# A change to a kernel

A Trainium2 kernel in Tile. Each change is traced through the code before it is run; then its result is given, and at the end why.

## The inputs

From the reference program:

~~~python
D_MODEL = 2048
BATCH = 1
SEQ = 256
DEPTH = 2
D_MIX = D_MODEL
EPS = 1e-6
SWA_HEAD_DIM = 64
SWA_HEADS = D_MIX // 2 // SWA_HEAD_DIM
SWA_KV_HEADS = 4
SWA_GROUP = SWA_HEADS // SWA_KV_HEADS
SWA_WIDTH = SWA_HEADS * SWA_HEAD_DIM
SWA_KV_WIDTH = SWA_KV_HEADS * SWA_HEAD_DIM
WINDOW = 128
ROT_DIM = SWA_HEAD_DIM // 4
ROPE_THETA = 500000.0
SG_WIDTH = D_MIX // 4
SG_GROUPS = 8
SG_GROUP_DIM = SG_WIDTH // SG_GROUPS
SG_CHUNK = 128
GLA_HEADS = 4
GLA_WIDTH = D_MIX // 4
GLA_DV = GLA_WIDTH // GLA_HEADS
GLA_DK = GLA_DV // 2
GLA_KEY_WIDTH = GLA_HEADS * GLA_DK
GLA_GATE_RANK = 16
GLA_GATE_TAU = 16.0
GLA_CHUNK = 64
IN_SIZES = (SWA_WIDTH, SWA_KV_WIDTH, SWA_KV_WIDTH,
            SG_WIDTH, SG_WIDTH,
            GLA_KEY_WIDTH, GLA_KEY_WIDTH, GLA_WIDTH,
            GLA_GATE_RANK,
            D_MIX)
IN_PROJ_WIDTH = SWA_WIDTH + 2 * SWA_KV_WIDTH + 2 * SG_WIDTH + 2 * GLA_KEY_WIDTH + GLA_WIDTH + GLA_GATE_RANK + D_MIX
CHUNK = 64
Q_BLOCK = 128
HA = 8
HB = 4
def setup_inputs(seed=0):
    out = dict(first_inputs(seed))
    for name, value in second_inputs(seed + 1).items():
        if name != "x":
            out[name + "_2"] = value
    return out
def setup_inputs(seed=0):
    import zlib
    import numpy as np
    out = dict(_drawn_inputs(seed))
    spreads = {}
    factors = {'swa_sinks': 7.861,
     'sg_ln_g': 6.328,
     'sg_ln_b': 8.0,
     'gla_b_gate': 3.141,
     'gla_norm_g': 2.973,
     'attn_norm_2': 3.655,
     'q_a_norm_2': 8.0,
     'kv_a_norm_2': 8.0,
     'lambda_q1_2': 7.929,
     'lambda_q2_2': 3.064,
     'lambda_k2_2': 3.648,
     'diff_subln_2': 5.616,
     'rel_bias_2': 7.268,
     'final_norm_2': 2.797}
    for name, (base, spread) in spreads.items():
        noise = np.random.default_rng([zlib.crc32(name.encode()), seed]).standard_normal(out[name].shape)
        drawn = base * np.exp(spread * noise) if base else spread * noise
        out[name] = __import__('jax').numpy.asarray(drawn.astype(out[name].dtype))
    for name, factor in factors.items():
        out[name] = (out[name] * factor).astype(out[name].dtype)
    return out
~~~

## The kernel

This version passes the check below. Parts that the changes do not touch are left out, as marked.

~~~python
import itertools
import math
from contextlib import ExitStack
import numpy as np
import concourse.bass as bass
import concourse.tile as tile
from concourse import mybir
from concourse._compat import with_exitstack
F32 = mybir.dt.float32
F32R = mybir.dt.float32r
I32 = mybir.dt.int32
U32 = mybir.dt.uint32
AF = mybir.ActivationFunctionType
ALU = mybir.AluOpType
AX = mybir.AxisListType
PSUM = bass.MemoryType.PSUM
ADD, SUB, MUL, MAX, MIN = ALU.add, ALU.subtract, ALU.mult, ALU.max, ALU.min
P = 128
S = 256
D = 2048
KT = D // P
DEPTH = 2
N1 = DEPTH
N2 = DEPTH
EPS = 1e-6
NEG = -1e30
DFF = 4 * D
C_ID, C_REV, C_ONE = 0, 128, 256
C_INV = 384
C_MISC = C_INV + 8
C_SWA = C_MISC + 8
C_CS = C_SWA + 256
C_LEV = C_CS + 128
C_CUM = C_LEV + 6 * 128
C_TAIL = C_CUM + 128
C_GM = C_TAIL + 128
C_MASK = C_GM + 7 * 128
C_MREV = C_MASK + 256
C_ALIBI = C_MREV + 256
C_END = C_ALIBI + 1024
# ... lines 41 to 71 left out
    m[:, C_MASK + P:C_MASK + 2 * P] = np.where(k // 64 <= q // 64, 0.0, NEG)
    m[:, C_MREV + P:C_MREV + 2 * P] = np.where(k // 64 <= (127 - q) // 64, 0.0, NEG)
    kk = np.arange(S)[None, :]
    qq = (P + i)[:, None]
    for h in range(4):
        slope = 2.0 ** (-8.0 * (h + 1.0) / 4)
        m[:, C_ALIBI + h * S:C_ALIBI + (h + 1) * S] = np.where(
            kk // 64 <= qq // 64, -slope * np.abs(qq - kk), NEG)
    return m
@with_exitstack
def kernel_body(
    ctx: ExitStack, tc: tile.TileContext,
    x, c, positions, w_mod, b_mod, g_pre, g_post, w_in, w_out, swa_sinks, sg_w, sg_b, sg_ln_g,
    sg_ln_b, gla_w_gate_up, gla_b_gate, gla_norm_g, attn_norm_2, w_in_2, q_a_norm_2,
    kv_a_norm_2, w_uq_2, w_ukv_2, lambda_q1_2, lambda_k1_2, lambda_q2_2, lambda_k2_2,
    diff_subln_2, rel_rev_2, w_o_2, mlp_norm_2, w_up_2, w_down_2, final_norm_2, cst, out,
):
    nc = tc.nc
    V, A, PE, G = nc.vector, nc.scalar, nc.tensor, nc.gpsimd
    const = ctx.enter_context(tc.tile_pool(name="const", bufs=1))
    wp = ctx.enter_context(tc.tile_pool(name="wp", bufs=3))
    ring = ctx.enter_context(tc.tile_pool(name="ring", bufs=1))
    half = ctx.enter_context(tc.tile_pool(name="half", bufs=5))
    gacc = ctx.enter_context(tc.tile_pool(name="gacc", bufs=2))
    dr = ctx.enter_context(tc.tile_pool(name="dr", bufs=1, space=bass.MemoryType.DRAM))
    sm = ctx.enter_context(tc.tile_pool(name="sm", bufs=36))
    mm = ctx.enter_context(tc.tile_pool(name="mm", bufs=3, space=PSUM))
    aux = ctx.enter_context(tc.tile_pool(name="aux", bufs=4, space=PSUM))
    fin = ctx.enter_context(tc.tile_pool(name="fin", bufs=1, space=PSUM))
    uid = itertools.count()
    BUFS = {"act": 38, "pr": 6, "s": 4, "pT": 3, "y": 4, "k": 6}
    def tm(tag, shape=(P, 512), dt=F32):
        return ring.tile(list(shape), dt, tag=tag, bufs=BUFS[tag], name=f"{tag}{next(uid)}")
    def act_tile():
        return tm("act", (P, 2, S), F32R)
    def small(n=16):
        return sm.tile([P, 16], F32, tag="s", name=f"s{next(uid)}")[:, :n]
    def half_tile():
        return half.tile([P, S], F32, tag="h", name=f"h{next(uid)}")
    def gate_load(t, on):
        V.tensor_copy(out=t[0:1, 0:1], in_=on)
    def bank(pool=None, shape=(P, 512)):
        pool = pool or aux
        return pool.tile(list(shape), F32, tag="b", name=f"b{next(uid)}")
    C_RES = C_SWA
    cs = const.tile([P, C_RES], F32, name="cs")
    nc.sync.dma_start(out=cs, in_=cst[:, :C_RES])
    ident = cs[:, C_ID:C_ID + P]
    rev = cs[:, C_REV:C_REV + P]
    ones = cs[:, C_ONE:C_ONE + P]
    neghalf = cs[:, C_MISC:C_MISC + 1]
    junk = const.tile([P, 512], mybir.dt.bfloat16, name="junk")
    X = [[None] * 4 for _ in range(2)]
    def x_load(src, on=None):
        for n in range(4):
            for t in range(2):
                X[t][n] = tm("act")
                if on is not None:
                    gate_load(X[t][n], on)
                nc.sync.dma_start(out=X[t][n], in_=src[t * P:(t + 1) * P, n * 512:(n + 1) * 512])
    fm = const.tile([P, 3 * P], F32, name="fm")
    fmap = {}
    def fm_load(g, parts, on=None):
        st = tm("y")
        if on is not None:
            gate_load(st, on)
        n = 0
# ... lines 139 to 146 left out
        V.tensor_copy(out=fm[:, g * P:g * P + n], in_=pb[:, :n])
    def both(name, ap):
        return [(name, l) for l in range(DEPTH)], ap.rearrange("l (r p) -> (l r) p", p=P)
    fm_load(0, [(["c"], c.rearrange("l (r p) -> (l r) p", p=P))])
    def fill_fm(on):
        fm_load(1, [both("bmod", b_mod), both("gpre", g_pre)], on)
        fm_load(2, [both("gpost", g_post), both("an", attn_norm_2), both("mn", mlp_norm_2), both("qn", q_a_norm_2),
                    both("kvn", kv_a_norm_2)], on)
    def fv(name, k0=0, n=1):
        o = fmap[name] + k0
        return fm[:, o:o + n]
    sc = const.tile([P, KT], F32, name="sc")
    A.activation(out=sc, in_=fv("c", 0, KT), func=AF.Silu)
    sink_bc = const.tile([P, DEPTH, 16], F32, name="sink_bc")
    def gain_row(ap):
        o = const.tile([P, P], F32, tag="gain", name=f"gain{next(uid)}")
        nc.sync.dma_start(out=o, in_=ap.partition_broadcast(P))
        return o
    sgb = const.tile([P, DEPTH, 8], F32, name="sgb")
    def fill_vectors():
        nc.gpsimd.dma_start(out=sink_bc, in_=swa_sinks.partition_broadcast(P))
        for l in range(DEPTH):
            st = tm("y")
            nc.gpsimd.dma_start(out=st[:8, :P], in_=sg_b[l])
            pb = bank()
            PE.transpose(pb[:, :8], st[:8, :P], ident[:8, :8])
            V.tensor_copy(out=sgb[:, l, :], in_=pb[:, :8])
    lam_init = [0.8 - 0.6 * math.exp(-0.3 * l) for l in range(DEPTH)]
    neglam = const.tile([P, DEPTH], F32, name="neglam")
    def fill_lambda():
# ... lines 177 to 180 left out
        for i in range(2):
            V.tensor_tensor(out=lp[:, i], in0=lt[:, 2 * i], in1=lt[:, 2 * i + 1], op=MUL)
        ls = small(4)
        V.tensor_reduce(out=ls.rearrange("p (i l) -> p i l", i=2), in_=lp, axis=AX.X, op=ADD)
        le = small(4)
        A.activation(out=le, in_=ls, func=AF.Exp)
        V.tensor_tensor(out=neglam, in0=le[:, 2:4], in1=le[:, 0:2], op=SUB)
# ... lines 188 to 190 left out
    def copy(eng, out, in_):
        if eng is A:
            A.copy(out=out, in_=in_)
        else:
            V.tensor_copy(out=out, in_=in_)
    def rstd(ss, n, width):
        a = small(width)
        V.tensor_scalar(out=a, in0=ss, scalar1=1.0 / n, scalar2=EPS, op0=MUL, op1=ADD)
        r = small(width)
        G.tensor_tensor(out=r, in0=a, in1=neghalf.to_broadcast([P, width]), op=ALU.pow)
        return r
    def put(dst, ps, scale=None):
        hi, lo = dst[:, 0, :], dst[:, 1, :]
        if scale is None:
            A.copy(out=hi, in_=ps)
            V.tensor_tensor(out=lo, in0=ps, in1=hi.bitcast(F32), op=SUB)
        else:
            A.activation(out=hi, in_=ps, func=AF.Copy, scale=scale)
            V.scalar_tensor_tensor(out=lo, in0=ps, scalar=scale, in1=hi.bitcast(F32), op0=MUL, op1=SUB)
    def put_sb(dst, full):
        hi, lo = dst[:, 0, :], dst[:, 1, :]
        A.copy(out=hi, in_=full)
        V.tensor_tensor(out=lo, in0=full, in1=hi.bitcast(F32), op=SUB)
    def raw_tile(tag="raw"):
        return wp.tile([P, 1024], F32, tag=tag, bufs={"raw": 5, "rawm": 2}[tag], name=f"{tag}{next(uid)}")
    def split(src, n):
        hi = wp.tile([P, 1024], F32R, tag="hi", name=f"hi{next(uid)}")
        lo = wp.tile([P, 1024], F32R, tag="lo", name=f"lo{next(uid)}")
        A.copy(out=hi[:, :n], in_=src)
        V.tensor_tensor(out=lo[:, :n], in0=src, in1=hi[:, :n].bitcast(F32), op=SUB)
        return hi, lo
# ... lines 222 to 235 left out
    def three(ps, xa, xb, wh, wl, first, last):
        PE.matmul(ps, lhsT=xa, rhs=wh, start=first, stop=False)
        PE.matmul(ps, lhsT=xa, rhs=wl, start=False, stop=False)
        PE.matmul(ps, lhsT=xb, rhs=wh, start=False, stop=last)
    late = []
    AGE = 2
    def settle(age=0):
        while late and bg["n"] - late[0][0] >= age:
            late.pop(0)[1]()
    bg = {"work": iter(()), "rate": 0.0, "due": 0.0, "n": 0}
    def background(gens, rate):
        bg.update(work=itertools.chain(*gens), rate=rate, due=0.0)
    def pump():
        bg["n"] += 1
        settle(AGE)
        bg["due"] += bg["rate"]
        while bg["due"] >= 1.0:
            bg["due"] -= 1.0
            next(bg["work"], None)
    def drain():
        for _ in bg["work"]:
            pass
        settle()
# ... lines 259 to 274 left out
    def gemm(w, xT, units, chunks, evict, after_unit=None):
        for ci, (n0, n) in enumerate(chunks):
            ps = gemm_chunk(w, xT, units, n0, n, after_unit)
            for t in range(2):
                evict(ci, t, ps[t])
    def softmax(ps, nh, nk, bias, scale, sink=None, rd=None):
        w = nk if sink is None else nk + 1
        s = tm("s", (P, 516))[:, :nh * w].rearrange("p (h k) -> p h k", h=nh)
        if sink is not None:
            V.tensor_copy(out=s[:, :, nk:], in_=sink.unsqueeze(2))
        for sl, ap in bias:
            V.scalar_tensor_tensor(out=s[:, sl, :nk], in0=ps[:, sl, :], scalar=scale, in1=ap, op0=MUL, op1=ADD)
        nm = small(nh)
        V.tensor_reduce(out=nm, in_=s, axis=AX.X, op=MAX, negate=True)
        den = small(nh)
        for h in range(nh):
            A.activation(out=s[:, h, :], in_=s[:, h, :], func=AF.Exp, bias=nm[:, h:h + 1],
                         accum_out=den[:, h:h + 1])
        if rd is None:
            rd = small(nh)
        V.reciprocal(out=rd, in_=den)
        return s[:, :, :nk], rd
    def turn(srcs, eng, m=None, tag="k"):
        pb = bank()
        for j, a in enumerate(srcs):
            if m is None:
                PE.transpose(pb[:, j * P:(j + 1) * P], a, ident)
            else:
                PE.matmul(pb[:, j * P:(j + 1) * P], lhsT=a, rhs=m, start=True, stop=True)
        o = tm(tag)
        copy(eng, o[:, :len(srcs) * P], pb[:, :len(srcs) * P])
        return o
    def y_turn(dst, ytm):
        for jj in range(0, 4, 2):
            pb = bank(shape=(P, 2, S))
            for j in range(2):
                for t in range(2):
                    PE.transpose(pb[:, j, t * P:(t + 1) * P], ytm[t][:, (jj + j) * P:(jj + j + 1) * P], ident)
            for j in range(2):
                put(dst[jj + j], pb[:, j, :])
    ssx = {}
    def x_done(t, n):
        if n == 0:
            ssx[t] = small(4)
        j = junk
        A.activation(out=j, in_=X[t][n], func=AF.Square, accum_out=ssx[t][:, n:n + 1])
    def x_rstd(t):
        a = small(1)
        V.tensor_reduce(out=a, in_=ssx[t], axis=AX.X, op=ADD)
        return rstd(a, D, 1)
    rope = const.tile([P, 2, 2, 16], F32, name="rope")
    def pieces(v):
        o, rest = [], v
        for _ in range(2):
            e = math.floor(math.log2(rest))
            q = math.floor(rest / 2.0 ** (e - 11)) * 2.0 ** (e - 11)
            o.append(q)
            rest -= q
        return o + [float(np.float32(rest))]
    magic = 1.5 * 2.0 ** 23
    def nearest(src, period):
        k = small(16)
        V.tensor_scalar(out=k, in0=src, scalar1=1.0 / period, scalar2=magic, op0=MUL, op1=ADD)
        V.tensor_scalar(out=k, in0=k, scalar1=-magic, scalar2=None, op0=ADD)
        return k
    def take(src, k, piece):
        V.scalar_tensor_tensor(out=src, in0=k, scalar=-piece, in1=src, op0=MUL, op1=ADD)
    def fill_rope():
# ... lines 343 to 345 left out
        V.tensor_copy(out=pf, in_=pi_)
        pb = bank()
        PE.transpose(pb[:, :2], pf, ident[:2, :2])
        ps2 = small(2)
        V.tensor_copy(out=ps2, in_=pb[:, :2])
        ang = small(16)
        for t in range(2):
            V.tensor_scalar(out=ang[:, 8 * t:8 * t + 8], in0=cs[:, C_INV:C_INV + 8], scalar1=ps2[:, t:t + 1],
# ... lines 354 to 367 left out
        V.tensor_scalar(out=ang, in0=ang, scalar1=lim, scalar2=-lim, op0=MIN, op1=MAX)
        sn = small(16)
        A.activation(out=sn, in_=ang, func=AF.Sin)
        ab = small(16)
        V.scalar_tensor_tensor(out=ab, in0=ang, scalar=-1.0, in1=ang, op0=MUL, op1=MAX)
        V.tensor_scalar(out=ab, in0=ab, scalar1=-1.0, scalar2=math.pi / 2, op0=MUL, op1=ADD)
        cn = small(16)
        A.activation(out=cn, in_=ab, func=AF.Sin)
        for t in range(2):
# ... lines 377 to 380 left out
    def rotate(buf, nh, cos2, sin2, hf):
        m1 = half_tile() if nh * 2 * hf <= S else tm("s")
        m2 = half_tile() if nh * 2 * hf <= S else tm("y")
        a = m1[:, :nh * 2 * hf].rearrange("p (h d) -> p h d", h=nh)
        b = m2[:, :nh * 2 * hf].rearrange("p (h d) -> p h d", h=nh)
        V.tensor_tensor(out=a, in0=buf, in1=cos2.unsqueeze(1).to_broadcast([P, nh, 2 * hf]), op=MUL)
        V.tensor_tensor(out=b[:, :, :hf], in0=buf[:, :, hf:],
                        in1=sin2[:, :hf].unsqueeze(1).to_broadcast([P, nh, hf]), op=MUL)
        V.tensor_tensor(out=b[:, :, hf:], in0=buf[:, :, :hf],
                        in1=sin2[:, hf:].unsqueeze(1).to_broadcast([P, nh, hf]), op=MUL)
        V.tensor_tensor(out=buf, in0=a, in1=b, op=ADD)
    mod = {}
    def gemv(l, part, k0, nk, eng, tag, into=None):
        if (l, part) not in mod:
            mod[l, part] = const.tile([P, KT], F32, name=f"mod{l}_{part}")
# ... lines 396 to 398 left out
        acc = gacc.tile([P, 1024], F32, tag="gacc", name=f"gacc{next(uid)}")[:, :n]
        for u in range(0, KT, per):
# ... lines 401 to 409 left out
                    eng.scalar_tensor_tensor(out=acc, in0=w, scalar=sc[:, u + k:u + k + 1], in1=acc, op0=MUL, op1=ADD)
            if u + per == KT:
                def finish():
                    pb = bank(fin) if into is None else into
                    for i in range(nk):
                        PE.matmul(pb[:, i:i + 1], lhsT=acc[:, i * P:(i + 1) * P], rhs=ones[:, 0:1],
                                  start=True, stop=True)
                    if into is None:
                        mod_done(l, part, k0, nk, pb)
                late.append((bg["n"], finish))
            yield
    def mod_done(l, part, k0, nk, pb):
        o = mod[l, part][:, k0:k0 + nk]
        V.tensor_tensor(out=o, in0=pb[:, :nk], in1=fv(("bmod", l), part * KT + k0, nk), op=ADD)
        if part == 1:
            V.scalar_tensor_tensor(out=o, in0=o, scalar=1.0, in1=fv(("gpre", l), k0, nk), op0=ADD, op1=MUL)
        elif part == 2:
            V.tensor_tensor(out=o, in0=o, in1=fv(("gpost", l), k0, nk), op=MUL)
    def gemv_pe(l, part, k0, nk, tag, pb):
        for i in range(nk):
            n0 = part * D + (k0 + i) * P
            for u in range(0, KT, 8):
                raw = raw_tile(tag)
                nc.sync.dma_start(
                    out=raw.rearrange("p (k n) -> p k n", k=8),
                    in_=w_mod[l, u * P:(u + 8) * P, n0:n0 + P].rearrange("(k p) n -> p k n", p=P))
                for k in range(8):
                    PE.matmul(pb[:, i:i + 1], lhsT=raw[:, k * P:(k + 1) * P], rhs=sc[:, u + k:u + k + 1],
                              start=(u + k == 0), stop=(u + k == KT - 1))
                yield
    def swa(l, q, kv, zs, yT):
        kb = bank(shape=(P, 2, S))
        for j in range(2):
            for t in range(2):
                PE.transpose(kb[:, j, t * P:(t + 1) * P], kv[t][:, j * P:(j + 1) * P], ident)
        kT = tm("k", (P, 2, S))
        copy(A, kT, kb)
        for cc in range(2):
            ys = []
            for t in range(2):
                qT = turn([q[cc][t][:, r * P:(r + 1) * P] for r in range(4)], A)
                nk = P * (t + 1)
                ob = bank()
                rda = small(8)
                nr = 4 // (t + 1)
                msk = mask1[:, S - nk:]
                for r0 in range(0, 4, nr):
                    sbs = [bank(), bank()]
                    for r in range(nr):
                        for g in range(2):
                            PE.matmul(sbs[g][:, r * nk:(r + 1) * nk],
                                      lhsT=qT[g * 64:(g + 1) * 64, (r0 + r) * P:(r0 + r + 1) * P],
                                      rhs=kT[g * 64:(g + 1) * 64, cc, 0:nk], start=True, stop=True)
                    for g in range(2):
                        h0 = g * 4 + r0
                        e, rd = softmax(sbs[g][:, :nr * nk].rearrange("p (h k) -> p h k", h=nr), nr, nk,
                                        [(slice(0, nr), msk.unsqueeze(1).to_broadcast([P, nr, nk]))], 0.125,
                                        sink_bc[:, l, cc * 8 + h0:cc * 8 + h0 + nr], rda[:, h0:h0 + nr])
                        pT = turn([e[:, h, b * P:(b + 1) * P] for h in range(nr) for b in range(t + 1)], A, tag="pT")
                        for r in range(nr):
                            col = (h0 + r) * 64
                            for b in range(t + 1):
                                o = (r * (t + 1) + b) * P
                                PE.matmul(ob[:, col:col + 64], lhsT=pT[:, o:o + P],
                                          rhs=kv[b][:, 256 + (2 * cc + g) * 64:256 + (2 * cc + g + 1) * 64],
                                          start=(b == 0), stop=(b == t))
                y = tm("y")
                V.tensor_tensor(out=y.rearrange("p (h d) -> p h d", h=8), in0=ob.rearrange("p (h d) -> p h d", h=8),
                                in1=rda.unsqueeze(2).to_broadcast([P, 8, 64]), op=MUL)
                V.tensor_tensor(out=y, in0=y, in1=zs[t][cc], op=MUL)
                ys.append(y)
            y_turn([yT[4 * cc + j] for j in range(4)], ys)
    def gla(l, qk, vg, cg, zs, yT):
        gc = []
        for o, n in ((C_LEV, 512), (C_LEV + 512, 512), (C_GM, 512), (C_GM + 512, 384)):
            k = tm("pr")
            gate_load(k, qk[1][0:1, 0:1])
            nc.sync.dma_start(out=k[:, :n], in_=cst[:, o:o + n])
            gc.append(k)
        gate_up = half.tile([17, S], F32, tag="h", name=f"gate_up{l}")
        nc.sync.dma_start(out=gate_up[0:16, :], in_=gla_w_gate_up[l])
        nc.sync.dma_start(out=gate_up[16:17, :], in_=gla_b_gate[l:l + 1, :])
        gng = gain_row(gla_norm_g[l])
        qT, kT = tm("k"), tm("k")
        for i, (o, dst) in enumerate(((0, qT), (256, kT))):
            pb = bank()
            for t in range(2):
                for hp in range(2):
                    PE.transpose(pb[:, (2 * t + hp) * P:(2 * t + hp + 1) * P],
                                 qk[t][:, o + hp * P:o + (hp + 1) * P], ident)
            A.activation(out=dst, in_=pb, func=AF.Copy, scale=1.0 if i else 0.125)
        la = tm("k", (P, 2, S))
        for t in range(2):
            pb = bank()
            PE.transpose(pb[:16, :P], cg[t], ident)
            ct = half_tile()
            V.memset(ct[:17, :P], 1.0)
            V.tensor_copy(out=ct[:16, :P], in_=pb[:16, :P])
            lb = bank()
            PE.matmul(lb[:, :256], lhsT=ct[:17, :P], rhs=gate_up, start=True, stop=True)
            e = tm("s")
            V.tensor_scalar(out=e[:, 256:], in0=lb[:, :256], scalar1=-1.0, scalar2=None, op0=MUL)
# ... lines 512 to 514 left out
            V.scalar_tensor_tensor(out=la[:, t, :], in0=lb[:, :256], scalar=0.0, in1=e[:, :256], op0=MIN, op1=SUB)
        blocks = [slice(i * P, (i + 1) * P) for i in range(4)]
        def decay(lv):
            eb = bank()
            for t in range(2):
                for hp in range(2):
                    PE.matmul(eb[:, blocks[2 * t + hp]], lhsT=la[:, t, hp * P:(hp + 1) * P],
                              rhs=gc[lv // 4][:, (lv % 4) * P:(lv % 4 + 1) * P], start=True, stop=True)
            e = tm("s", (P, 516))[:, :512]
            A.activation(out=e, in_=eb, func=AF.Exp)
            return e
        acc = [tm("k"), tm("k")]
        decays = {0: decay(0)}
        for lv in (6, 0, 1, 2, 3, 4, 5):
            if lv == 6:
                qe, ke = qT, kT
            else:
                ke = decays.pop(lv)
                qe = tm("pT")
                V.tensor_tensor(out=qe, in0=ke, in1=qT, op=MUL)
                V.tensor_tensor(out=ke, in0=ke, in1=kT, op=MUL)
                decays[lv + 1] = decay(lv + 1)
            sbs = [bank(), bank()]
            for bl in blocks:
                for g in range(2):
                    o = slice(g * 64, (g + 1) * 64)
                    PE.matmul(sbs[g][:, bl], lhsT=ke[o, bl], rhs=qe[o, bl], start=True, stop=True)
            mk = gc[2 + lv // 4][:, (lv % 4) * P:(lv % 4 + 1) * P].unsqueeze(1)
            for g in range(2):
                a3, s3 = (v.rearrange("p (h t) -> p h t", h=4) for v in (acc[g], sbs[g]))
                if lv == 6:
                    V.tensor_tensor(out=a3, in0=s3, in1=mk.to_broadcast([P, 4, P]), op=MUL)
                else:
                    V.copy_predicated(out=a3, mask=mk.bitcast(U32).to_broadcast([P, 4, P]), data=s3)
        eb = decays.pop(6)
        qb = tm("pT")
        V.tensor_tensor(out=qb, in0=eb, in1=qT, op=MUL)
        tb = bank(shape=(P, 2, S))
        for t in range(2):
            PE.matmul(tb[:, t, :], lhsT=gc[1][:, 384:512], rhs=la[:, t, :], start=True, stop=True)
        kd = tm("s", (P, 516))[:, :512].rearrange("p (t d) -> p t d", t=2)
        A.activation(out=kd, in_=tb, func=AF.Exp)
        for t in range(2):
            V.tensor_tensor(out=kd[:, t, :], in0=kd[:, t, :], in1=qk[t][:, 256:512], op=MUL)
        states = [None]
        for c_ in range(3):
            t, ci = divmod(c_, 2)
            r = slice(ci * 64, (ci + 1) * 64)
            new = half.tile([P, 2, P], F32, tag="st", bufs=3, name=f"st{next(uid)}")
            ub = bank(shape=(P, 2, S))
            for hp in range(2):
                PE.matmul(ub[:, hp, :], lhsT=kd[r, t, hp * P:(hp + 1) * P], rhs=vg[t][r, hp * 256:(hp + 1) * 256],
                          start=True, stop=True)
            for hp in range(2):
                for g in range(2):
                    d = slice(g * 64, (g + 1) * 64)
                    if c_ == 0:
                        V.tensor_copy(out=new[d, hp, :], in_=ub[d, hp, g * P:(g + 1) * P])
                    else:
                        last = (2 * t + hp) * P + ci * 64 + 63
                        V.scalar_tensor_tensor(out=new[d, hp, :], in0=states[-1][d, hp, :], scalar=eb[d, last:last + 1],
                                               in1=ub[d, hp, g * P:(g + 1) * P], op0=MUL, op1=ADD)
            states.append(new)
        obs = [bank(), bank()]
        for t in range(2):
            for hp in range(2):
                bl = blocks[2 * t + hp]
                for g in range(2):
                    d = slice(g * 64, (g + 1) * 64)
                    v = vg[t][:, (2 * hp + g) * P:(2 * hp + g + 1) * P]
                    for ci in range(2):
# ... lines 586 to 595 left out
        ys = [head_norm([obs[h % 2][:, blocks[2 * t + h // 2]] for h in range(4)], gng, zs[t][3]) for t in range(2)]
        y_turn([yT[12 + j] for j in range(4)], ys)
    def head_norm(hs, gain, z=None):
# ... lines 599 to 609 left out
        return y
    def sgate(l, u, v, wT, zs, yT):
        lg, lb = tm("k"), tm("k")
        for a in (lg, lb):
            gate_load(a, v[1][0:1, 0:1])
        nc.sync.dma_start(out=lg, in_=sg_ln_g[l].partition_broadcast(P))
        nc.sync.dma_start(out=lb, in_=sg_ln_b[l].partition_broadcast(P))
        ys = []
        for t in range(2):
            st = small(6)
            V.bn_stats(out=st, in_=v[t])
            mv = small(2)
            V.bn_aggr(out=mv, in_=st)
            r = rstd(mv[:, 1:2], 1, 1)
            V.tensor_scalar(out=v[t], in0=v[t], scalar1=mv[:, 0:1], scalar2=r, op0=SUB, op1=MUL)
            V.tensor_tensor(out=v[t], in0=v[t], in1=lg, op=MUL)
            V.tensor_tensor(out=v[t], in0=v[t], in1=lb, op=ADD)
            V.tensor_tensor(out=u[t], in0=u[t], in1=zs[t][2], op=MUL)
            ob = bank()
            for g in range(8):
                PE.matmul(ob[:, g * 64:(g + 1) * 64], lhsT=wT[g // 4][:, (g % 4) * P:(g % 4 + 1) * P],
                          rhs=v[t][:, g * 64:(g + 1) * 64], start=True, stop=True)
            y = tm("y")
            V.tensor_tensor(out=y.rearrange("p (h d) -> p h d", h=8), in0=ob.rearrange("p (h d) -> p h d", h=8),
                            in1=sgb[:, l, :].unsqueeze(2).to_broadcast([P, 8, 64]), op=ADD)
            V.tensor_tensor(out=y, in0=y, in1=u[t], op=MUL)
            ys.append(y)
        y_turn([yT[8 + j] for j in range(4)], ys)
    CH1 = {"q0": (0, 512), "q1": (512, 512), "kv": (1024, 512), "su": (1536, 512), "sv": (2048, 512),
           "qk": (2560, 512), "v0": (3072, 264), "v1": (3336, 264)}
    CH1.update({f"z{j}": (3600 + 512 * j, 512) for j in range(4)})
    def make_hT(l, n, rb, hT, whole):
        for jj in range(0, 4, 2):
# ... lines 643 to 646 left out
            for j in range(2):
# ... lines 648 to 651 left out
                if kt in whole:
                    hT[kt] = tm("act")[:, :S]
                    A.activation(out=hT[kt], in_=f, func=AF.Identity, bias=sh)
                    continue
# ... lines 656 to 659 left out
    def block1(l, phases, split_k, order, prepare, need_gate, whole=()):
        r = [x_rstd(t) for t in range(2)]
        pb = bank()
        for t in range(2):
            dg = half_tile()
            A.activation(out=dg[:, :P], in_=ident, func=AF.Copy, scale=r[t])
            PE.matmul(pb[:, t * P:(t + 1) * P], lhsT=ones, rhs=dg[:, :P], start=True, stop=True)
        rb = const.tile([P, S], F32, tag="rb", name=f"rb{l}")
        V.tensor_copy(out=rb, in_=pb[:, :S])
        hT, yT, val = {}, {}, {}
        def ytiles(k0, n):
            for k in range(k0, k0 + n):
                yT[k] = act_tile()
        def home(name, t):
            if (name, t) not in val:
                val[name, t] = small(16) if name == "cg" else tm("pr" if name == "kv" else "act")
            return val[name, t]
        def places(name, t, ps):
            if name == "v0":
                return [("v", home("v", t)[:, :264], ps)]
            if name == "v1":
                return [("v", home("v", t)[:, 264:], ps[:, :248]), ("cg", home("cg", t), ps[:, 248:])]
            return [(name, home(name, t), ps)]
        def finish(name, t, src):
            if name in ("q0", "q1"):
                o = val[name, t] = tm("pr")
                for g in range(2):
                    A.copy(out=o.rearrange("p (r g d) -> p g r d", r=4, g=2)[:, g],
                           in_=src.rearrange("p (g r d) -> p g r d", r=4, g=2)[:, g])
                rotate(o.rearrange("p (h d) -> p h d", h=8)[:, :, :16], 8, rope[:, t, 0, :], rope[:, t, 1, :], 8)
                return
            for nm, o, a in places(name, t, src):
                if src is val.get((name, t)):
                    a = o
                if name[0] == "z":
                    A.activation(out=o, in_=a, func=AF.Silu)
                elif name[0] == "s":
                    A.activation(out=o, in_=a, func=AF.Gelu_apprx_tanh)
                elif a is not o:
                    A.copy(out=o, in_=a)
                if name == "kv":
                    rotate(o[:, :256].rearrange("p (h d) -> p h d", h=4)[:, :, :16], 4,
                           rope[:, t, 0, :], rope[:, t, 1, :], 8)
        def project(name, units, first, last):
            ps = gemm_chunk(w_in[l], hT, units, *CH1[name], pump, whole)
            for t in range(2):
                if first and last:
                    finish(name, t, ps[t])
                    continue
                for nm, o, a in places(name, t, ps[t]):
                    if first:
                        A.copy(out=o, in_=a)
                    else:
                        V.tensor_tensor(out=o, in0=a, in1=o, op=ADD)
                if last and name[0] != "v":
                    finish(name, t, val[name, t])
        wT = []
        def get(name):
            return [val[name, t] for t in range(2)]
        def mix(name):
            zs = [[val.get((f"z{j}", t)) for j in range(4)] for t in range(2)]
            if name == "SWA":
                ytiles(0, 8)
                swa(l, [get("q0"), get("q1")], get("kv"), zs, yT)
            elif name == "GLA":
                ytiles(12, 4)
                gla(l, get("qk"), get("v"), get("cg"), zs, yT)
            else:
                for i in range(2):
                    wr = tm("s", (P, 4, P))
                    gate_load(wr[:, 0, :], val["z1", 1][0:1, 0:1])
                    nc.sync.dma_start(out=wr, in_=sg_w[l, 4 * i:4 * i + 4].rearrange("g t s -> t g s"))
                    G.affine_select(out=wr, in_=wr, pattern=[[0, 4], [-1, P]], compare_op=ALU.is_ge, fill=0.0,
                                    base=0, channel_multiplier=1)
                    wT.append(turn([wr[:, j, :] for j in range(4)], A))
                ytiles(8, 4)
                sgate(l, get("su"), get("sv"), wT, zs, yT)
        def enter(p):
            prepare(p)
            for k0 in phases[p]:
                make_hT(l, k0 // 4, rb, hT, whole)
        enter(0)
        for p, units in enumerate(phases):
            end = p == len(phases) - 1
            now = [n for n in order if end or n in CH1 and (split_k is None or n in split_k)]
            for i, name in enumerate(now):
                if not end and i == len(now) - AHEAD:
                    enter(p + 1)
                if name not in CH1:
                    mix(name)
                elif split_k is None or name in split_k:
                    project(name, units, p == 0, end)
                else:
                    project(name, sum(phases, ()), True, True)
        ggb = []
        def gate_rows():
            gg = mod[l, 2]
            for n in range(4):
                ggb.append(tm("act"))
                pb = bank()
                for j in range(4):
                    dg = half_tile()
                    A.activation(out=dg[:, :P], in_=ident, func=AF.Copy, scale=gg[:, 4 * n + j:4 * n + j + 1])
                    PE.matmul(pb[:, j * P:(j + 1) * P], lhsT=ones, rhs=dg[:, :P], start=True, stop=True)
                A.copy(out=ggb[n], in_=pb)
        outs = [[None] * 4 for _ in range(2)]
        sso = [small(4) for _ in range(2)]
        def ev_half(ci, t, ps):
            o = tm("act")
            outs[t][ci] = o
            A.copy(out=o, in_=ps)
        def ev_o(ci, t, ps):
            o = outs[t][ci]
            V.tensor_tensor(out=o, in0=ps, in1=o, op=ADD)
            A.activation(out=junk, in_=o, func=AF.Square, accum_out=sso[t][:, ci:ci + 1])
            V.tensor_tensor(out=o, in0=o, in1=ggb[ci], op=MUL)
        chunks = [(512 * j, 512) for j in range(4)]
        gemm(w_out[l], yT, (0, 4, 8), chunks, ev_half, pump)
        x_load(x[0] if l == 0 else spill, val["v", 1][0:1, 0:1])
        need_gate()
        gate_rows()
        gemm(w_out[l], yT, (12,), chunks, ev_o, pump)
        drain()
        ro = []
        for t in range(2):
            a = small(1)
            V.tensor_reduce(out=a, in_=sso[t], axis=AX.X, op=ADD)
            ro.append(rstd(a, D, 1))
        for n in range(4):
            for t in range(2):
# ... lines 790 to 793 left out
    def x_turn(n, gname, dst):
        for jj in range(0, 4, 2):
            pb = bank(shape=(P, 2, S))
            for j in range(2):
                kt = 4 * n + jj + j
                for t in range(2):
                    PE.transpose(pb[:, j, t * P:(t + 1) * P], X[t][n][:, (jj + j) * P:(jj + j + 1) * P], ident)
            for j in range(2):
                kt = 4 * n + jj + j
                dst[kt] = act_tile()
                put(dst[kt], pb[:, j, :], scale=fv(gname, kt))
    def attend(nheads, score, bias, scale, vals, dst, m=None):
        for h0 in range(0, nheads, 4):
            pts = {}
            for t, hs in ((0, range(h0, h0 + 4)), (1, range(h0, h0 + 2)), (1, range(h0 + 2, h0 + 4))):
                nk = P * (t + 1)
                nh = len(hs)
                sb = bank()
                for i, h in enumerate(hs):
                    score(t, h, sb[:, i * nk:(i + 1) * nk], nk)
                e, rd = softmax(sb[:, :nh * nk].rearrange("p (h k) -> p h k", h=nh), nh, nk, bias(t, hs[0], nh), scale)
                V.tensor_tensor(out=e, in0=e, in1=rd.unsqueeze(2).to_broadcast([P, nh, nk]), op=MUL)
                pT = turn([e[:, i, b * P:(b + 1) * P] for i in range(nh) for b in range(t + 1)], A, m, tag="pT")
                for i, h in enumerate(hs):
                    for b in range(t + 1):
                        o = (i * (t + 1) + b) * P
                        pts[t, h, b] = pT[:, o:o + P]
            for h in range(h0, h0 + 4, 2):
                ob = bank(shape=(P, 2, S))
                for i in range(2):
                    for t in range(2):
                        for b in range(t + 1):
                            PE.matmul(ob[:, i, t * P:(t + 1) * P], lhsT=vals(b, h + i), rhs=pts[t, h + i, b],
                                      start=(b == 0), stop=(b == t))
                for i in range(2):
# ... lines 829 to 831 left out
    def block2(l, xT, r):
# ... lines 833 to 835 left out
        def ev_p0(ci, t, ps):
            o = tm("k")
            p0[t][ci] = o
            A.activation(out=o[:, :288], in_=ps, func=AF.Copy, scale=r[t])
        gemm(w_in_2[l], xT, units, [(0, 288), (288, 288)], ev_p0)
        pr = [[None] * 3 for _ in range(2)]
        def ev_p(ci, t, ps):
            pr[t][ci] = tm("pr")
            A.activation(out=pr[t][ci], in_=ps, func=AF.Copy, scale=r[t])
# ... lines 845 to 935 left out
        def score_a(t, h, o, nk):
            PE.matmul(o, lhsT=qn[h][:, t * P:(t + 1) * P], rhs=kn[h][:, :nk], start=True, stop=False)
            PE.matmul(o, lhsT=qrT[t][:, (h // 2) * P:(h // 2 + 1) * P], rhs=krz[:, h % 2, :nk],
                      start=False, stop=True)
        def bias_a(t, h, nh):
            nk = P * (t + 1)
            return [(slice(0, nh), msk[:, S - nk:S].unsqueeze(1).to_broadcast([P, nh, nk]))]
# ... lines 943 to 945 left out
        qT = [turn([pr[t][0][:, h * P:(h + 1) * P] for h in range(4)], A) for t in range(2)]
        kT = [turn([pr[t][1][:, h * P:(h + 1) * P] for h in range(4)], A) for t in range(2)]
# ... lines 948 to 954 left out
        V.tensor_scalar(out=sub, in0=sub, scalar1=1.0 - lam_init[l], scalar2=None, op0=MUL)
        ys = []
# ... lines 957 to 990 left out
        pr = [[None] * 3 for _ in range(2)]
        gemm(w_in_2[l], xT, units, [(2112 + 512 * j, 512) for j in range(3)], ev_p)
        qT = [turn([pr[t][0][:, h * P:(h + 1) * P] for h in range(4)], A, rev) for t in range(2)]
        kT = [turn([pr[t][1][:, h * P:(h + 1) * P] for h in range(4)], A) for t in range(2)]
        vc = [pr[t][2] for t in range(2)]
        rb = [tm("act") for _ in range(3)]
        srcs = [(0, 0, 4, 0), (1, 0, 2, 1), (1, 2, 2, 2)]
        for t, h0, nh, i in srcs:
            nk = P * (t + 1)
            gate_load(rb[i], vc[1][0:1, 0:1])
            v = rb[i].rearrange("p (h k) -> p h k", h=nh)
            nc.sync.dma_start(out=v, in_=bass.AP(rel_rev_2.tensor, (l * 4 + h0) * 384 + 129 - P * t,
                                                 [[1, P], [384, nh], [1, nk]]))
            V.tensor_tensor(out=v, in0=v, in1=msk[:, 512 - nk:512].unsqueeze(1).to_broadcast([P, nh, nk]), op=ADD)
        def score_c(t, h, o, nk):
            for b in range(t + 1):
                PE.matmul(o[:, b * P:(b + 1) * P], lhsT=qT[t][:, h * P:(h + 1) * P], rhs=kT[b][:, h * P:(h + 1) * P],
                          start=True, stop=True)
        def bias_c(t, h, nh):
            i = 0 if t == 0 else 1 + h // 2
            return [(slice(0, nh), rb[i].rearrange("p (h k) -> p h k", h=nh))]
        mc = {}
        attend(4, score_c, bias_c, 128 ** -0.5, lambda b, h: vc[b][:, h * P:(h + 1) * P], mc, m=rev)
# ... lines 1014 to 1016 left out
        def ev_o(ci, t, ps):
            xc = X[t][ci]
            V.tensor_tensor(out=xc, in0=ps, in1=xc, op=ADD)
            x_done(t, ci)
            if t == 1:
                x_turn(ci, ("mn", l), mT)
        gemm(w_o_2[l], mix, units, [(512 * j, 512) for j in range(4)], ev_o)
        r2 = []
        for t in range(2):
            a = x_rstd(t)
            b = small(1)
            V.tensor_tensor(out=b, in0=a, in1=a, op=MUL)
            r2.append(b)
        hT = {}
        nT = {}
# ... lines 1032 to 1053 left out
        def down(qd):
            def ev(ci, t, ps):
                xc = X[t][ci]
                V.scalar_tensor_tensor(out=xc, in0=ps, scalar=r2[t], in1=xc, op0=MUL, op1=ADD)
                if qd == 7:
                    x_done(t, ci)
                    if l + 1 == N2:
                        last[t].append(tm("s", (P, 516))[:, :512] if t else tm("pr"))
                        if ci < 3:
                            V.tensor_tensor(out=last[t][ci], in0=xc, in1=gains[ci], op=MUL)
                    elif t == 1:
                        x_turn(ci, ("an", l + 1), nT)
            gemm(w_down_2[l], hT, tuple(range(qd * 8, qd * 8 + 8, 4)), [(512 * j, 512) for j in range(4)], ev)
        if l + 1 == N2:
            for n in range(4):
                gains.append(tm("y"))
                gate_load(gains[n], r2[1][0:1, :])
                nc.sync.dma_start(out=gains[n], in_=final_norm_2[n * 512:(n + 1) * 512].partition_broadcast(P))
        up(0)
        for qd in range(1, 8):
            up(qd)
            down(qd - 1)
        down(7)
        return nT
    def small2(t):
        o = rope2_t[t]
        return o
    rope2_c = const.tile([P, 2, 128], F32, name="rope2")
    rope2_t = [rope2_c[:, t, :] for t in range(2)]
    def fill_rope2():
        rp = tm("y")
        nc.gpsimd.dma_start(out=rp[:, :128], in_=cst[:, C_CS:C_CS + 128])
        for t in range(2):
            co, si = rp[:, 64 * t:64 * t + 32], rp[:, 64 * t + 32:64 * t + 64]
            V.tensor_copy(out=rope2_t[t][:, 0:32], in_=co)
            V.tensor_copy(out=rope2_t[t][:, 32:64], in_=co)
            V.tensor_scalar(out=rope2_t[t][:, 64:96], in0=si, scalar1=-1.0, scalar2=None, op0=MUL)
            V.tensor_copy(out=rope2_t[t][:, 96:128], in_=si)
    spill = dr.tile([S, D], F32, name="spill")
    def mods(l, part, *ranges, eng=V, tag="rawm"):
        return [gemv(l, part, k0, nk, eng, tag) for k0, nk in ranges]
    def run(gens):
        for g in gens:
            for _ in g:
                pass
        settle()
    ORDER = ["q0", "q1", "kv", "z0", "z1", "SWA", "su", "sv", "z2", "SG", "qk", "v0", "v1", "z3", "GLA"]
    def prepare0(p):
        drain()
        if p == 0:
            background(mods(0, 1, (4, 4)) + mods(0, 0, (4, 4)), 16 / UN0)
        elif p == 1:
            fill_rope()
            fill_vectors()
            background(mods(0, 1, (8, 4)) + mods(0, 0, (8, 4)), 16 / UN0)
        elif p == 2:
            background(mods(0, 1, (12, 4)) + mods(0, 0, (12, 4)), 16 / UN0)
        else:
            background(mods(0, 2, (0, 8), (8, 8)) + mods(1, 1, (0, 8)) + mods(1, 0, (0, 8)), 64 / RATE0)
    def prepare1(p):
        drain()
        if p == 0:
            background(mods(1, 1, (8, 8)) + mods(1, 0, (8, 8)), 32 / UN1)
        else:
            background(mods(1, 2, (0, 8), (8, 8)), 32 / RATE1)
    AHEAD = 2
    UN0 = 8
    UN1 = 24
    RATE1 = 44
    NPE = 2
    RATE0 = 30
    SPLIT0 = ("q0", "q1", "kv", "z0", "z1", "su", "sv", "z2", "qk", "v0", "v1")
    WHOLE0 = (3, 7, 11, 15)
    pb = bank()
    scale, shift = mods(0, 1, (0, 4), tag="raw")[0], gemv_pe(0, 0, 0, NPE, "raw", pb)
    for i in range(4):
        next(scale)
        next(shift, None)
    fill_fm(None)
    run([scale])
    x_load(x[0])
    for n in range(4):
        for t in range(2):
            x_done(t, n)
    run([gemv(0, 0, NPE, 4 - NPE, V, "raw", pb[:, NPE:])])
    mod_done(0, 0, 0, 4, pb)
    mask1 = const.tile([P, 512], F32, tag="mask", name="mask1")[:, :S]
    nc.gpsimd.dma_start(out=mask1, in_=cst[:, C_SWA:C_SWA + S])
    if N1:
        block1(0, [(0,), (4,), (8,), (12,)], SPLIT0, ORDER, prepare0, lambda: None, WHOLE0)
    if N1 > 1:
        block1(1, [(0, 4), (8, 12)], None, ["z0", "z1", "z2", "z3"] + [n for n in ORDER if n[0] != "z"],
               prepare1, drain)
    if N2:
        fill_lambda()
        fill_rope2()
        msk = const.tile([P, 512], F32, tag="mask", name="msk")
        nc.sync.dma_start(out=msk, in_=cst[:, C_MASK:C_MASK + 512])
        xT = {}
        for n in range(4):
            x_turn(n, ("an", 0), xT)
# ... lines 1155 to 1172 left out
_INS = ['x', 'c', 'positions', 'w_mod', 'b_mod', 'g_pre', 'g_post', 'w_in', 'w_out', 'swa_sinks', 'sg_w', 'sg_b',
# ... lines 1174 to 1176 left out
_OUTS = [((1, S, D), 'float32')]
def _layout(name, a):
    if name == 'rel_bias_2':
        a = np.concatenate([a[..., ::-1], np.repeat(a[..., :1], 64, axis=-1)], axis=-1)
    return np.ascontiguousarray(a)
def kernel(**inputs):
# ... lines 1183 to 1187 left out
    for name, a in named:
        arrays[f"in_{name}_dram"] = a
        args.append(nc.dram_tensor(f"in_{name}_dram", a.shape, mybir.dt.from_np(a.dtype), kind="ExternalInput").ap())
    for i, (shape, dtype) in enumerate(_OUTS):
        dt = mybir.dt.from_np(np.dtype(dtype))
        args.append(nc.dram_tensor(f"out_{i}_dram", shape, dt, kind="ExternalOutput").ap())
# ... lines 1194 to 1198 left out
~~~

## The check

Each version is built for the chip and then run in the instruction-level simulator with its race detector on. The run must end, and the outputs must be finite and agree with the reference within bounds. A version can fail by a data race, a semaphore race, a deadlock, NaN or inf, wrong values, a read of memory that it has not written, or a refusal by the build. The simulator fills memory that was never written with NaN and refuses most reads of bytes that still belong to an earlier tile. Tile gives a tile its slot at its first write; tiles of one tag take their slots in the order in which the code first writes them, while other ready work may be reordered; a deadlock over slots is found when the kernel is built.

## Change 1, to the kernel above

~~~diff
--- before.py
+++ after.py
@@ -99,7 +99,7 @@
     aux = ctx.enter_context(tc.tile_pool(name="aux", bufs=4, space=PSUM))
     fin = ctx.enter_context(tc.tile_pool(name="fin", bufs=1, space=PSUM))
     uid = itertools.count()
-    BUFS = {"act": 38, "pr": 6, "s": 4, "pT": 3, "y": 4, "k": 6}
+    BUFS = {"act": 34, "pr": 6, "s": 4, "pT": 3, "y": 4, "k": 6}
     def tm(tag, shape=(P, 512), dt=F32):
         return ring.tile(list(shape), dt, tag=tag, bufs=BUFS[tag], name=f"{tag}{next(uid)}")
     def act_tile():
~~~

### Trace

1. The single hunk changes `BUFS["act"]` from 38 to 34. It touches only the `act` ring: X tiles, hT, projection homes, yT, `outs`, `ggb` and block2's tiles. Each slot holds [P,512] F32 or [P,2,S] F32R, 2048 bytes per partition either way. No index, bank or semaphore line changes. SBUF use falls by 8 KiB, so space is not at risk.

2. Who holds `act` slots in block1? `x_load` writes 8. hT takes 16 in all, by `tm("act")[:, :S]` for `whole` and presumably `act_tile` otherwise (those make_hT lines are left out). `home` takes `"pr" if name == "kv" else "act"`, and `cg` is small. So q0, q1, z0..z3, su, sv, qk and v take two each: 20 when all are partial sums.

3. Block1 layer 0, phases (0),(4),(8),(12). SPLIT0 lacks z3, so the homes are 18. `enter(1)` comes before v0: X 6, hT 4, homes 16, new hT 4, total 30. `enter(2)`: X 4, hT 8, homes 18, new 4, at most 34. `enter(3)`: the first pair gives X 2 + hT 12 + 18 + 2 = 34. The second pair follows the last transposes of X[t][3], giving 0 + 12 + 18 + 4 = 34, provided the hidden lines transpose a pair before writing it, as the jj/j structure suggests. It fits with nothing spare.

4. Layer 0, last phase: does SWA fit? The q0 and q1 homes die after `finish` copies them to `pr`. z3 is projected later with `sum(phases, ())`, so all 16 hT live on. At the last `y_turn`: hT 16, su/sv/z2/qk/v 10, yT 8, and z1[1], still read by `gate_load(wr[:, 0, :], val["z1", 1][0:1, 0:1])`. That is 35. The two gate loads need only z1[1] and `s` slots, which the softmaxes free, so they can be moved ahead of the write of yT[7]. This place can resolve by reordering; it is not certain to fail.

5. Layer 0 afterwards: SG peaks at hT 16 + qk 2 + v 2 + yT 12 = 32, and z3 brings 34. In the w_out stage yT 16 + outs 8 + X 8 + v[1], which `x_load` still reads, come to at most 33. `ggb` follows once yT[0..11] are read, so it needs no more than 34.

6. Block1 layer 1 has phases [(0, 4), (8, 12)] and `split_k` None, so every name is partial in phase 0. `now` is z0, z1, z2, z3, q0, q1, kv, su, sv, qk, v0, v1. At `i == len(now) - AHEAD`, i = 10 (v0), `enter(1)` runs first. Homes then: z 8, q 4, su/sv 4, qk 2 = 18. hT[0..7] hold 8 and X[.][2..3] hold 4, total 30.

7. `enter(1)` writes hT[8..15]. n=2 peaks at 32. n=3 first pair: X 2 + hT 14 + 18 = 34. Second pair: X 0 + hT 16 + 18 = 34. All slots are full and no X tile remains to release.

8. Next in tag order is v. `project("v0", ..., first=True)` does `A.copy(out=o, in_=a)` into `home("v", 0)`, its first write: tile 35, then 36 for t=1. Which of the 34 can be released first? hT[0..7] are read by v1's phase 0 matmuls. hT[8..15] are read only in phase 1. The homes are added to in phase 1 and used after.

9. Can v1's matmuls run ahead of v0's evictions and free hT[0..7]? v0 holds one accumulator per t, undrained. The pool `mm` has `bufs=3`, and v1 needs two more, 4 in all. A 264-wide pair is 528 F32, over one 512-F32 bank, so t=0 and t=1 cannot share. gemm_chunk is left out; `mm` is the evident pool for its `ps[t]`. v1's t=1 waits for a v0 bank, v0's eviction waits for an `act` slot, and the slot waits for v1's t=1 reads of hT. Phase 1 accumulators come later still in the same tag. The cycle closes, and reordering does not open it.

10. With 38 slots, the same point needs 36 and passes, and step 4's 38-count upper bound fits too, which agrees with the constant.

11. No overwrite of live data follows, because Tile withholds the slot rather than sharing it. Step 4's place is met earlier but can resolve; step 9's cycle holds on every schedule. The forecast is a slot deadlock found when the kernel is built, at the first write of v in block1 layer 1. The residual doubt is gemm_chunk's hidden pool choice.

Verdict before the run: it deadlocks (chance of passing: 6 in 100).

### Result

The version deadlocked.

~~~text
DeadlockException: Deadlock detected!
Tile msk_8177 (needed by I-8178, InstDMACopy from kernel.py::1151) is waiting for a slot of tag 'mask' of pool 'const' (bufs=1); all of that tag's slots are held by mask1_253.
Tile s1473_6269 (needed by I-6270, InstTensorCopy from kernel.py::284) is waiting for a slot of tag 's' of pool 'ring' (bufs=4); all of that tag's slots are held by s1444_6161, s1449_6183, s1461_6223, s1466_6243.
Tile gain2221_9606 (needed by I-9607, InstDMACopy from kernel.py::163) is waiting for a slot of tag 'gain' of pool 'const' (bufs=1); all of that tag's slots are held by gain1647_7054.
Tile b1287_5424 (needed by I-5434, InstMatmult from kernel.py::237) is waiting for a slot of tag 'b' of pool 'mm' (bufs=3); all of that tag's slots are held by b1268_5340, b1269_5341, b1286_5423.
Tile act1284_5419 (needed by I-5420, InstTensorCopy from kernel.py::711) is waiting for a slot of tag 'act' of pool 'ring' (bufs=34); all of that tag's slots are held by act1034_4328, act1036_4333, act1039_4343, act1041_4348, act1044_4358, act1046_4363, act1049_4373, act1051_4378, act1069_4462, act1070_4464, act1088_4549, act1089_4551, act1106_4633, act1107_4635, act1125_4720, act1126_4722, act1144_4807, act1145_4809, act1162_4891, act1163_4893, act1202_5077, act1203_5079, act1220_5161, act1221_5163, act1239_5248, act1240_5250, act1250_5287, act1252_5292, act1255_5302, act1257_5307, act1260_53 [cut]
Tile hi1299_5484 (needed by I-5486, InstTensorCopy from kernel.py::219) is waiting for a slot of tag 'hi' of pool 'wp' (bufs=3); all of that tag's slots are held by hi1289_5427, hi1292_5445, hi1296_5466.
Tile raw1321_5592 (needed by I-5593, InstDMACopy from kernel.py::225) is waiting for a slot of tag 'raw' of pool 'wp' (bufs=5); all of that tag's slots are held by raw1298_5482, raw1305_5508, raw1308_5526, raw1312_5547, raw1315_5565.
If the tiles on a line above must be live at the same time, raise bufs= for their tag or give some of them another tag.
[cut]
~~~

## Trying a fix

Steps 8 and 9 found it: act1284, v's first home, waits with all 34 slots of `act` held, while b1287 waits for `mm` (3 slots, b1268, b1269, b1286). Step 8's count of 34 + 2 requires 36 slots, two fewer than the original 38.

~~~diff
--- before.py
+++ after.py
@@ -100,5 +100,5 @@
     fin = ctx.enter_context(tc.tile_pool(name="fin", bufs=1, space=PSUM))
     uid = itertools.count()
-    BUFS = {"act": 34, "pr": 6, "s": 4, "pT": 3, "y": 4, "k": 6}
+    BUFS = {"act": 36, "pr": 6, "s": 4, "pT": 3, "y": 4, "k": 6}
     def tm(tag, shape=(P, 512), dt=F32):
         return ring.tile(list(shape), dt, tag=tag, bufs=BUFS[tag], name=f"{tag}{next(uid)}")
~~~

Both v homes fit beside 16 hT and 18 other homes, so v0's banks drain and v1 proceeds. Layer 0 counts 35 at most. In block2, the third `x_turn` inside `ev_o` likely counts X 8, mix 16 and mT 12, exactly 36. The hidden MLP and attention tiles may need 37 or 38, a second deadlock that the first would have hidden; that is the main risk. Space stays 4 KiB per partition below the original. Chance of passing: 66 in 100.

The patched version passed the check.

The patched version passed, so 36 slots suffice for the whole kernel; it was not run on a chip. The patch cures the fault. It gives back two of the four slots cut and keeps 4 KiB per partition of the 8 KiB saved. The forecast's block2 count partly guessed at left-out lines; the pass shows no deadlock there, but does not prove that count. No try had 35 slots. The words "requires 36 slots" in the try claim too much: 36 tiles are live there, and 36 slots are enough, but a 35th slot would let v0's t=0 bank drain. v1's t=1 matmuls could then get that bank and finish the reads that free hT[0..7], so the cycle of step 9 is not shown to close with 35.

## Why change 1 failed

The deciding rule, in the settings and in the message, is that a tile takes its slot at its first write and waits if none is free. With `split_k` None, layer 1 keeps every home of phase 0 until phase 1, so a prefetch of hT[8..15] before v0 leaves no slot to spare. The original 38 slots protected these lines: two more than the 36 tiles counted at this place.

On a chip. The build stops while the instructions are being ordered, so no program exists and nothing reaches a chip.

The trace in hindsight. Steps 6 to 9 decided it, and the cause is the real one. Step 3, "total 30": with X released as that step assumes, the peak at `enter(1)` is 28 (6+4+16+2, then 4+4+16+4). Step 5, "SG peaks at hT 16 + qk 2 + v 2 + yT 12 = 32": SG is entered with 16+8+10 = 34; 32 is the count once su, sv and z2 are gone. Step 10, "step 4's 38-count upper bound": step 4 counted 35. Its "needs 36" is the count of live tiles; the argument of step 9 shows a deadlock with 34 slots, but not with 35. Step 9 guessed the pool, since gemm_chunk is left out; the message shows `mm` with three slots held and a matmul waiting. Step 3's pair order in make_hT was also assumed. The stall on layer 1's v home suggests that step 4's tight place resolved with 34 slots; the patched version has 36, one more than that step counts.

To carry over. When a ring's `bufs` is cut, count live tiles at each prefetch of the next phase, including the first write after it, and check whether the readers that would free a slot themselves wait on PSUM banks held by the blocked eviction.
